# A change to a kernel

A Trainium2 kernel in Tile for eight cores. Each change is traced through the code before it is run; then its result is given, and at the end why.

## The inputs

From the reference program:

~~~python
D_MODEL = 1024
BATCH = 1
SEQ = 1024
DEPTH = 1
CHUNK = 64
N_MIXERS = 2
D_FF = 2816
N_Q_HEADS = 16
N_KV_HEADS = 4
HEAD_DIM = 64
GQA_GROUP = N_Q_HEADS // N_KV_HEADS
Q_DIM = N_Q_HEADS * HEAD_DIM
KV_DIM = N_KV_HEADS * HEAD_DIM
QKV_DIM = Q_DIM + 2 * KV_DIM
WINDOW = 128
WINDOW_CHUNKS = WINDOW // CHUNK
N_PREV_CHUNKS = WINDOW_CHUNKS - 1
KEY_SPAN = WINDOW_CHUNKS * CHUNK
EXPAND = 2
D_INNER = EXPAND * D_MODEL
SSM_HEAD_DIM = 64
SSM_HEADS = D_INNER // SSM_HEAD_DIM
SSM_GROUPS = 8
HEADS_PER_GROUP = SSM_HEADS // SSM_GROUPS
D_STATE = 128
CONV_WIDTH = 4
CONV_DIM = D_INNER + 2 * SSM_GROUPS * D_STATE
IN_PROJ_DIM = D_INNER + CONV_DIM + SSM_HEADS
DT_MIN = 0.001
DT_MAX = 0.1
NORM_EPS = 1e-6
kernel_name = "hybrid_swa_sink_mamba2_macaron"
~~~

The reference program's inputs, by name, type and shape, before any split over the cores:

~~~text
x: bfloat16 [1, 1024, 1024]
ffn1_norm: bfloat16 [1, 1024]
ffn1_w_gate: bfloat16 [1, 1024, 2816]
ffn1_w_up: bfloat16 [1, 1024, 2816]
ffn1_w_down: bfloat16 [1, 2816, 1024]
mix_norm: bfloat16 [1, 1024]
ffn2_norm: bfloat16 [1, 1024]
ffn2_w_gate: bfloat16 [1, 1024, 2816]
ffn2_w_up: bfloat16 [1, 1024, 2816]
ffn2_w_down: bfloat16 [1, 2816, 1024]
attn_w_qkv: bfloat16 [1, 1024, 1536]
attn_b_qkv: bfloat16 [1, 1536]
attn_sinks: bfloat16 [1, 16]
attn_w_o: bfloat16 [1, 1024, 1024]
attn_b_o: bfloat16 [1, 1024]
ssm_w_in: bfloat16 [0, 1024, 6176]
ssm_conv_w: bfloat16 [0, 4, 4096]
ssm_conv_b: bfloat16 [0, 4096]
ssm_dt_bias: bfloat16 [0, 32]
ssm_a_log: bfloat16 [0, 32]
ssm_d: bfloat16 [0, 32]
ssm_norm: bfloat16 [0, 2048]
ssm_w_out: bfloat16 [0, 2048, 1024]
final_norm: bfloat16 [1024]
~~~

## The kernel

This version passes the check below.

~~~python
import ml_dtypes
import numpy as np
import concourse.bass as bass
from concourse import mybir
from concourse.libnrt import (
    PhysicalAddress,
    get_dma_mask_from_physical,
    logical_to_physical_core_id,
)
F32 = mybir.dt.float32
F16 = mybir.dt.float16
BF16 = mybir.dt.bfloat16
ALU = mybir.AluOpType
ACTF = mybir.ActivationFunctionType
AX = mybir.AxisListType
POOL = mybir.EngineType.Pool
ORDERED = {POOL, mybir.EngineType.PE, mybir.EngineType.DVE, mybir.EngineType.Activation}
P = 128
D = 1024
KT = 8
FS = 1408
CH = [256, 384, 384, 384]
CH0 = [0, 256, 640, 1024]
NEG = -1.0e30
ASCALE = 1.0 / 16.0
def input_shard_spec():
    return {
        "ffn1_w_gate": (None, None, "hbm"),
        "ffn1_w_up": (None, None, "hbm"),
        "ffn1_w_down": (None, "hbm", None),
        "ffn2_w_gate": (None, None, "hbm"),
        "ffn2_w_up": (None, None, "hbm"),
        "ffn2_w_down": (None, "hbm", None),
        "attn_w_o": (None, "hbm", None),
        "attn_sinks": (None, "hbm"),
    }
def kernel(tc, ins, outs):
    nc = tc.nc
    out = outs[0]
    mask_np = np.zeros((8, P), ml_dtypes.bfloat16)
    mask_np[0:2, 0:64] = NEG
    mask_dram = nc.inline_tensor(mask_np, name="first_chunk_mask")
    ident_dram = nc.inline_tensor(np.eye(P, dtype=np.float16), name="ident16")
    from contextlib import ExitStack
    with ExitStack() as es:
        cst = es.enter_context(tc.sbuf_pool(name="cst", bufs=1))
        wp = es.enter_context(tc.sbuf_pool(name="wp", bufs=1))
        ap = es.enter_context(tc.sbuf_pool(name="ap", bufs=1))
        sp = es.enter_context(tc.sbuf_pool(name="sp", bufs=2))
        sgp = es.enter_context(tc.sbuf_pool(name="sgp", bufs=4))
        acc = es.enter_context(tc.psum_pool(name="acc", bufs=6))
        yps = es.enter_context(tc.psum_pool(name="yps", bufs=1))
        es.enter_context(tc.manual_schedule(engines=ORDERED))
        ident = cst.tile([P, P], F16, name="ident")
        rows1 = cst.tile([8, P], BF16, name="rows1")
        nc.scalar.dma_start(out=rows1[:], in_=ins["ffn1_norm"][0].rearrange("(k p) -> k p", p=P))
        nc.scalar.dma_start(out=ident[:], in_=ident_dram[:])
        nc.scalar.preload_act_table(ACTF.Exp)
        stream = []
        def after(d, other, reason):
            tc.add_manual_dep(
                d.ins, other.ins.name, mybir.DependencyInfo(mybir.DependencyClass.Sync, mybir.DependencyReason.DATA), reason=reason
            )
        def wload(dst, src, depth=3, gate=None):
            d = nc.sync.dma_start(out=dst, in_=src)
            if len(stream) >= depth:
                after(d, stream[-depth], "short weight queue")
            if gate is not None:
                after(d, gate, "the exchange goes first")
            stream.append(d)
        pid_s = nc.sync.partition_id()
        x_sb = [ap.tile([P, D], BF16, name=f"x{b}") for b in range(2)]
        def load_x(b):
            nc.sync.dma_start(out=x_sb[b][:], in_=ins["x"][0][bass.ds((pid_s // 2) * P + b * 512, P), :])
        load_x(0)
        def load_gu(n, c, depth=3):
            wg = wp.tile([P, KT, CH[c]], BF16, name=f"wg_{n}_{c}", tag=f"wg{c}")
            wu = wp.tile([P, KT, CH[c]], BF16, name=f"wu_{n}_{c}", tag=f"wu{c}")
            ks = 4 if c == 0 else 2
            for k in range(0, KT, ks):
                for t, s in ((wg, "gate"), (wu, "up")):
                    src = ins[f"ffn{n}_w_{s}"][0].rearrange("(k p) f -> p k f", p=P)
                    wload(t[:, k : k + ks, :], src[:, k : k + ks, CH0[c] : CH0[c] + CH[c]], depth)
            if n == 1 and c == 0:
                load_x(1)
            return wg, wu
        def load_wd(n, depth=3):
            tiles = [wp.tile([P, 2 if f < 10 else 1, D], BF16, name=f"wd_{n}_{f}", tag=f"wd{f}") for f in range(0, 11, 2)]
            src = ins[f"ffn{n}_w_down"][0].rearrange("(k p) d -> p k d", p=P)
            for sl in H:
                for i, t in enumerate(tiles):
                    wload(t[:, :, sl], src[:, 2 * i : min(2 * i + 2, 11), sl], depth)
            return [tiles[f // 2][:, f % 2, :] for f in range(11)]
        H = [slice(0, 512), slice(512, 1024)]
        gu1 = [load_gu(1, c, 5) for c in range(4)]
        wd1 = load_wd(1, 5)
        hb_s = pid_s % 2
        wqkv = ins["attn_w_qkv"][0].rearrange("(k p) f -> p k f", p=P)
        wk = wp.tile([P, KT, P], BF16, name="wk")
        wv = wp.tile([P, KT, P], BF16, name="wv")
        wq = wp.tile([P, KT, 512], BF16, name="wq")
        wo = wp.tile([P, 4, D], BF16, name="wo")
        boB = cst.tile([P, D], BF16, name="boB")
        fnB = cst.tile([P, D], BF16, name="fnB")
        def load_attn(gate):
            wload(wv[:], wqkv[:, :, bass.ds(hb_s * 128 + 1280, 128)], gate=gate)
            wload(wk[:], wqkv[:, :, bass.ds(hb_s * 128 + 1024, 128)])
            for k in range(0, 8, 2):
                wload(wq[:, k : k + 2, :], wqkv[:, k : k + 2, bass.ds(hb_s * 512, 512)])
            wload(boB[:], ins["attn_b_o"][:, :].to_broadcast([P, D]))
            wosrc = ins["attn_w_o"][0].rearrange("(k p) d -> p k d", p=P)
            for k in range(4):
                wload(wo[:, k, :], wosrc[:, k, :])
        def load_ffn2():
            gu = [load_gu(2, c) for c in range(4)]
            wd = load_wd(2)
            wload(fnB[:], ins["final_norm"][None, :].to_broadcast([P, D]))
            return gu, wd
        warm_w = cst.tile([P, 512], BF16, name="warm_w")
        nc.vector.memset(warm_w[:], 0.0)
        def keep_warm(n):
            wps = acc.tile([P, 512], F32, name="wps", tag="acc")
            for i in range(n):
                nc.tensor.matmul(wps[:], warm_w[:, 0:P], warm_w[:], start=True, stop=True)
        keep_warm(16)
        ident_b = cst.tile([P, P], BF16, name="ident_b")
        nc.vector.tensor_copy(ident_b[:], ident[:])
        mhalf = cst.tile([P, 1], F32, name="mhalf")
        nc.vector.memset(mhalf[:], -0.5)
        cols = cst.tile([P, 32], F32, name="cols")
        cols1 = cst.tile([P, 8], F32, name="cols1")
        cols_ps = acc.tile([P, 32], BF16, name="cols_ps", tag="acc")
        nc.tensor.transpose(cols_ps[:, 0:8], rows1[:], ident_b[0:8, 0:8])
        nc.vector.tensor_copy(cols1[:], cols_ps[:, 0:8])
        rows = cst.tile([32, P], BF16, name="rows")
        bvB = cst.tile([P, P], BF16, name="bvB")
        sinkB = cst.tile([P, 8], BF16, name="sinkB")
        maskr = cst.tile([1, P], BF16, name="maskr")
        ones = cst.tile([1, 64], BF16, name="ones")
        nsink = cst.tile([P, 8], F32, name="nsink")
        sinkf = cst.tile([P, 8], F32, name="sinkf")
        def load_consts():
            pid_g = nc.gpsimd.partition_id()
            hb_g = pid_g % 2
            bq = ins["attn_b_qkv"]
            nc.gpsimd.memset(rows[:], 0.0)
            nc.gpsimd.dma_start(out=rows[8:16, :], in_=ins["mix_norm"][0].rearrange("(k p) -> k p", p=P))
            nc.gpsimd.dma_start(out=rows[16:24, :], in_=ins["ffn2_norm"][0].rearrange("(k p) -> k p", p=P))
            nc.gpsimd.dma_start(out=rows[0:4, :], in_=bq[0][bass.ds(hb_g * 512, 512)].rearrange("(k p) -> k p", p=P))
            nc.gpsimd.dma_start(out=rows[4:5, :], in_=bq[:, bass.ds(hb_g * 128 + 1024, 128)])
            nc.gpsimd.dma_start(out=bvB[:], in_=bq[:, bass.ds(hb_g * 128 + 1280, 128)].to_broadcast([P, P]))
            nc.gpsimd.dma_start(out=sinkB[:], in_=ins["attn_sinks"][:, :].to_broadcast([P, 8]))
            nc.gpsimd.dma_start(out=maskr[:], in_=mask_dram[bass.ds(pid_g, 1), :])
            nc.gpsimd.memset(ones[:], 1.0)
        def prep_consts():
            cps = acc.tile([P, 32], BF16, name="cps", tag="acc")
            nc.tensor.transpose(cps[:, 0:24], rows[0:24, :], ident_b[0:24, 0:24])
            nc.vector.tensor_copy(cols[:, 0:24], cps[:, 0:24])
            nc.vector.tensor_scalar(nsink[:], sinkB[:], -1.0, None, op0=ALU.mult)
            nc.vector.tensor_copy(sinkf[:], sinkB[:])
        def sumsq(x_t, halves=((0, 512), (512, 512))):
            ss = sp.tile([P, 2], F32, name="ss", tag="ss")
            for i, (a, n) in enumerate(halves):
                junk = sp.tile([P, n], F16, name="junk", tag="junk")
                nc.scalar.activation(junk[:], x_t[:, a : a + n], ACTF.Square, scale=1.0 / 32.0, accum_out=ss[:, i : i + 1])
            return ss
        def rstd_of(ss, n):
            r = sp.tile([P, 1], F32, name="rstd", tag="rstd")
            nc.gpsimd.tensor_scalar(ss[:, 0:1], ss[:, 0:1], 1e-6, None, op0=ALU.add)
            if n == 2:
                nc.gpsimd.tensor_tensor(ss[:, 0:1], ss[:, 0:1], ss[:, 1:2], op=ALU.add)
            nc.gpsimd.tensor_tensor(r[:], ss[:, 0:1], mhalf[:], op=ALU.pow)
            return r
        def normalize(x_t, r):
            hn = sp.tile([P, D], F16, name="hn", tag="hn")
            nc.vector.tensor_scalar(hn[:, 0:512], x_t[:, 0:512], r[:], None, op0=ALU.mult)
            nc.scalar.activation(hn[:, 512:1024], x_t[:, 512:1024], ACTF.Copy, scale=r[:])
            return hn
        def to_T(hn, wc, widx, dst, split=True):
            for a, n in ((0, 4), (4, 2), (6, 2)):
                tp = acc.tile([P, n, P], F16, name="tp", tag="acc")
                for k in range(n):
                    nc.tensor.transpose(tp[:, k, :], hn[:, (a + k) * P : (a + k + 1) * P], ident[:])
                if a < 4 or (a == 4 and split):
                    nc.vector.tensor_tensor(
                        dst[:, a : a + n, :], tp[:], wc[:, widx + a : widx + a + n].unsqueeze(2).to_broadcast([P, n, P]), op=ALU.mult
                    )
                else:
                    for k in range(n):
                        nc.scalar.activation(dst[:, a + k, :], tp[:, k, :], ACTF.Copy, scale=wc[:, widx + a + k : widx + a + k + 1])
        CI = [(c, fi) for c in range(4) for fi in range(CH[c] // P)]
        def gate_up(wgu, f, hT, act):
            c, fi = CI[f]
            gu = acc.tile([P, 2, P], F32, name="gu", tag="acc")
            for j, w in enumerate(wgu[c]):
                for k in range(KT):
                    nc.tensor.matmul(gu[:, j, :], w[:, k, fi * P : (fi + 1) * P], hT[:, k, :], start=(k == 0), stop=(k == KT - 1))
            th = sgp.tile([P, P], F32, name="th", tag="th")
            nc.scalar.activation(th[:], gu[:, 0, :], ACTF.Tanh, scale=0.5)
            vv = sgp.tile([P, P], F32, name="vv", tag="vv")
            nc.vector.scalar_tensor_tensor(vv[:], th[:], 1.0, gu[:, 0, :], op0=ALU.add, op1=ALU.mult)
            nc.vector.scalar_tensor_tensor(act[:, f, :], gu[:, 1, :], 0.5 * ASCALE, vv[:], op0=ALU.mult, op1=ALU.mult)
        def new_y():
            return [yps.tile([P, 512], F32, name=f"y{hf}", tag=f"y{hf}") for hf in range(2)]
        def down(y, hf, act, wd, fs=range(11)):
            for f in fs:
                nc.tensor.matmul(y[hf][:], act[:, f, :], wd[f][:, H[hf]], start=(f == 0), stop=(f == 10))
        class Exchange:
            def __init__(self, key, y, base, mul):
                self.key, self.y, self.base, self.mul = key, y, base, mul
                self.ys = sp.tile([P, D], F16, name="ys", tag="ys")
                self.xr = sp.tile([P, D], F32, name="xr", tag="xr")
                self.xn = ap.tile([P, D], F32, name="xn%d%d" % key, tag="x%d%d" % (key[0] % 2, key[1]))
                self.ss = sp.tile([P, 2], F32, name="ss", tag="ss")
            def evict(self, hf, eng):
                if eng is nc.scalar:
                    return nc.scalar.activation(self.ys[:, H[hf]], self.y[hf][:], ACTF.Copy)
                return nc.vector.tensor_copy(self.ys[:, H[hf]], self.y[hf][:])
            def send(self):
                dst = yrecv[self.key]
                for arm in arms():
                    pa = phys(arm, (arm.logical % 8) ^ 1)
                    for hf in range(2):
                        cc.remote_dma(
                            dst[:, H[hf]],
                            self.ys[:, H[hf]],
                            remote_sem=sem_y[self.key][hf],
                            pid=pa.pnc,
                            routing_id=pa.rid,
                            dma_engine_mask=mask_of(arm, pa),
                        )
            def base_add(self, hf):
                nc.vector.scalar_tensor_tensor(
                    self.xr[:, H[hf]], self.y[hf][:], self.mul, self.base[:, H[hf]], op0=ALU.mult, op1=ALU.add
                )
            def merge(self, hf):
                dst = yrecv[self.key]
                cc.wait_inc(sem_y[self.key][hf], 16, acquire=[dst[:, H[hf]]])
                nc.vector.scalar_tensor_tensor(
                    self.xn[:, H[hf]], dst[:, H[hf]], self.mul, self.xr[:, H[hf]], op0=ALU.mult, op1=ALU.add
                )
                junk = sp.tile([P, 512], F16, name="junk", tag="junk")
                nc.scalar.activation(junk[:], self.xn[:, H[hf]], ACTF.Square, scale=1.0 / 32.0, accum_out=self.ss[:, hf : hf + 1])
            def rstd(self):
                return rstd_of(self.ss, 2)
        MF = 0.5 / ASCALE
        hT1 = [ap.tile([P, KT, P], F16, name=f"hT1_{b}") for b in range(2)]
        act1 = [ap.tile([P, 11, P], F16, name=f"act1_{b}", tag=f"act{b}") for b in range(2)]
        r0 = rstd_of(sumsq(x_sb[0]), 2)
        hn0 = normalize(x_sb[0], r0)
        to_T(hn0, cols1, 0, hT1[0])
        r1 = rstd_of(sumsq(x_sb[1]), 2)
        gate_up(gu1, 0, hT1[0], act1[0])
        hn1 = normalize(x_sb[1], r1)
        gate_up(gu1, 1, hT1[0], act1[0])
        to_T(hn1, cols1, 0, hT1[1])
        load_consts()
        yrecv = {(s, b): ap.tile([P, D], F16, name=f"yr_{s}_{b}") for s in (1, 2, 3) for b in range(2)}
        hx_recv = [ap.tile([P, 2, P], F16, name=f"hx_recv{b}") for b in range(2)]
        hx_send = [ap.tile([P, 2, P], F16, name=f"hx_send{b}") for b in range(2)]
        gath = [ap.tile([P, 3, D], BF16, name=f"gath{b}") for b in range(2)]
        for b in range(2):
            nc.gpsimd.memset(hx_send[b][0:64, 1, :], 0.0)
            nc.gpsimd.memset(gath[b][:], 0.0)
        cc = es.enter_context(
            tc.collective(
                replica_groups=[list(range(8))],
                shared_outs=[t[:] for t in yrecv.values()] + [h[:] for h in hx_recv] + [g[:] for g in gath],
                sems=18,
            )
        )
        sem_y = {k: cc.sems[2 * i : 2 * i + 2] for i, k in enumerate(yrecv)}
        sem_h = cc.sems[12:14]
        sem_g = [[cc.sems[14]] * 3, cc.sems[15:18]]
        def phys(arm, r):
            base = arm.logical - arm.logical % 8
            return PhysicalAddress.from_phys(logical_to_physical_core_id(base + r, arm.node_id_4, trn_type="TRN2"))
        def mask_of(arm, pa):
            return get_dma_mask_from_physical(arm.pa.phys, pa.phys)
        def mask8(arm, pa):
            m = mask_of(arm, pa)
            return sum(1 << i for i in [i for i in range(16) if m >> i & 1][:8])
        def arms():
            return tc.SwitchCoreId([POOL], n=512)
        def halo_send(b):
            for arm in arms():
                rk = arm.logical % 8
                pa = phys(arm, (rk + 2) % 8)
                m = mask8(arm, pa)
                if rk < 6:
                    cc.remote_dma(hx_recv[b][:], hx_send[b][:], remote_sem=sem_h[b], pid=pa.pnc, routing_id=pa.rid, dma_engine_mask=m)
                elif b == 0:
                    for o in range(2):
                        cc.remote_dma(hx_recv[o][:], hx_send[0][:], remote_sem=sem_h[o], pid=pa.pnc, routing_id=pa.rid, dma_engine_mask=m)
        qT = [ap.tile([P, 4, P], F16, name=f"qT{b}") for b in range(2)]
        kT = [ap.tile([P, 2, 192], F16, name=f"kT{b}") for b in range(2)]
        vP = [[ap.tile([P, P], F16, name=f"vP{b}{i}") for i in range(2)] for b in range(2)]
        hT2 = [ap.tile([P, KT, P], F16, name=f"hT2_{b}") for b in range(2)]
        def kv(b):
            h = hT2[b]
            kp = acc.tile([P, P], F32, name="kp", tag="acc")
            vp = acc.tile([P, P], F32, name="vp", tag="acc")
            for k in range(KT):
                nc.tensor.matmul(vp[:], h[:, k, :], wv[:, k, :], start=(k == 0), stop=(k == KT - 1))
            for k in range(KT):
                nc.tensor.matmul(kp[:], wk[:, k, :], h[:, k, :], start=(k == 0), stop=(k == KT - 1))
            nc.vector.tensor_tensor(hx_send[b][64:128, 1, :], vp[64:128, :], bvB[64:128, :], op=ALU.add)
            lo, hi = slice(0, 64), slice(64, 128)
            nc.scalar.activation(kT[b][lo, 0, 64:192], kp[lo, :], ACTF.Identity, bias=cols[lo, 4:5])
            nc.scalar.activation(kT[b][hi, 1, 64:192], kp[hi, :], ACTF.Identity, bias=cols[hi, 4:5])
            nc.vector.tensor_copy(kT[b][hi, 0, 64:192], kT[b][lo, 0, 64:192])
            nc.vector.tensor_copy(kT[b][lo, 1, 64:192], kT[b][hi, 1, 64:192])
            nc.vector.tensor_copy(hx_send[b][:, 0, :].rearrange("p (v t) -> p v t", v=2), kT[b][:, :, 128:192])
            halo_send(b)
            nc.vector.tensor_tensor(vP[b][1][:], vp[:], bvB[:], op=ALU.add)
            nc.vector.tensor_tensor(vP[b][0][64:128, :], vp[0:64, :], bvB[0:64, :], op=ALU.add)
        def q_proj(b, split=True):
            h = hT2[b]
            for jp in range(2):
                qp = acc.tile([P, 2, P], F32, name="qp", tag="acc")
                for j in range(2):
                    for k in range(KT):
                        nc.tensor.matmul(
                            qp[:, j, :], wq[:, k, (2 * jp + j) * P : (2 * jp + j + 1) * P], h[:, k, :], start=(k == 0), stop=(k == KT - 1)
                        )
                for j in (2 * jp, 2 * jp + 1):
                    if jp == 0 or not split:
                        nc.scalar.activation(qT[b][:, j, :], qp[:, j - 2 * jp, :], ACTF.Identity, bias=cols[:, j : j + 1])
                    else:
                        nc.vector.tensor_scalar(qT[b][:, j, :], qp[:, j - 2, :], cols[:, j : j + 1], None, op0=ALU.add)
        def halo_in(b):
            cc.wait_inc(sem_h[b], 8, acquire=[hx_recv[b][:]])
            nc.vector.tensor_copy(kT[b][:, :, 0:64], hx_recv[b][:, 0, :].rearrange("p (v t) -> p v t", v=2))
            nc.vector.tensor_copy(vP[b][0][0:64, :], hx_recv[b][64:128, 1, :])
        def scores(b):
            sc = [acc.tile([P, 4, P], F32, name=f"sc{e}", tag="acc") for e in range(2)]
            for e in range(2):
                rs = slice(e * 64, e * 64 + 64)
                for jj in range(4):
                    for i in range(2):
                        nc.tensor.matmul(
                            sc[e][i * 64 : i * 64 + 64, jj, :],
                            qT[b][rs, jj, i * 64 : i * 64 + 64],
                            kT[b][rs, jj // 2, i * 64 : i * 64 + P],
                            start=True,
                            stop=(b + i > 0),
                        )
                        if b + i == 0:
                            nc.tensor.matmul(sc[e][0:64, jj, :], ones[:], maskr[:], start=False, stop=True)
            return sc
        def softmax_tiles():
            pr = sp.tile([P, 2, 4, P], F16, name="pr", tag="pr")
            return [pr] + [sp.tile([P, 2, 4], F32, name=n, tag=n) for n in ("mx", "nm", "sm", "st", "ri")]
        def softmax(sc, sfx, e):
            pr, mx, nm, sm, st, ri = sfx
            sk = [t[:].rearrange("p (j e) -> p e j", e=2) for t in (nsink, sinkf)]
            nc.vector.tensor_reduce(mx[:, e, :], sc[e][:], axis=AX.X, op=ALU.max)
            nc.vector.scalar_tensor_tensor(nm[:, e], mx[:, e], -0.125, sk[0][:, e], op0=ALU.mult, op1=ALU.min)
            nc.vector.tensor_tensor(st[:, e], nm[:, e], sk[1][:, e], op=ALU.add)
            for jj in range(4):
                nc.scalar.activation(
                    pr[:, e, jj, :], sc[e][:, jj, :], ACTF.Exp, bias=nm[:, e, jj : jj + 1], scale=0.125, accum_out=sm[:, e, jj : jj + 1]
                )
            nc.scalar.activation(st[:, e], st[:, e], ACTF.Exp)
        def softmax_scale(sfx, e):
            pr, mx, nm, sm, st, ri = sfx
            nc.vector.tensor_tensor(ri[:, e], sm[:, e], st[:, e], op=ALU.add)
            nc.vector.reciprocal(ri[:, e], ri[:, e])
            for jj in range(4):
                nc.vector.tensor_scalar(pr[:, e, jj, :], pr[:, e, jj, :], ri[:, e, jj : jj + 1], None, op0=ALU.mult)
        def p_transpose(pr, pt, e):
            pt_ps = acc.tile([P, 4, P], F16, name="pt_ps", tag="acc")
            for jj in range(4):
                nc.tensor.transpose(pt_ps[:, jj, :], pr[:, e, jj, :], ident[:])
            nc.scalar.activation(pt[:, e], pt_ps[:], ACTF.Copy)
        def pv(b, pt, between=None):
            oT = sp.tile([P, 4, P], F16, name="oT", tag="oT")
            for jp in range(2):
                op = acc.tile([P, 2, P], F32, name="op", tag="acc")
                for e in range(2):
                    for j in range(2):
                        for i in range(2):
                            nc.tensor.matmul(
                                op[e * 64 : e * 64 + 64, j, i * 64 : i * 64 + 64],
                                vP[b][i][:, jp * 64 : jp * 64 + 64],
                                pt[:, e, 2 * jp + j, i * 64 : i * 64 + 64],
                                start=True,
                                stop=True,
                            )
                if jp == 0:
                    nc.vector.tensor_copy(oT[:, 0:2], op[:])
                    if between is not None:
                        between()
                else:
                    nc.scalar.activation(oT[:, 2:4], op[:], ACTF.Copy)
            return oT
        def w_o(y, hf, oT):
            for j in range(4):
                nc.tensor.matmul(y[hf][:], oT[:, j, :], wo[:, j, H[hf]], start=(j == 0), stop=(j == 3))
        def add_bo(x):
            nc.vector.tensor_tensor(x[:], x[:], boB[:], op=ALU.add)
        def final(b, ex, queues):
            xf = sp.tile([P, D], F32, name="xf", tag="xr")
            fo = ap.tile([P, D], BF16, name=f"fo{b}")
            for hf in range(2):
                nc.vector.tensor_tensor(xf[:, H[hf]], ex.xn[:, H[hf]], fnB[:, H[hf]], op=ALU.mult)
            r = ex.rstd()
            nc.vector.tensor_scalar(fo[:, H[0]], xf[:, H[0]], r[:], None, op0=ALU.mult)
            nc.scalar.activation(fo[:, H[1]], xf[:, H[1]], ACTF.Copy, scale=r[:])
            for arm in arms():
                rk = arm.logical % 8
                pa = phys(arm, 0)
                sl = H[rk % 2]
                if rk // 2 > 0:
                    cc.remote_dma(
                        gath[b][:, rk // 2 - 1, sl],
                        fo[:, sl],
                        remote_sem=sem_g[b][rk // 2 - 1],
                        pid=pa.pnc,
                        routing_id=pa.rid,
                        dma_engine_mask=mask8(arm, pa),
                    )
                if rk == 0:
                    if b == 0:
                        cc.wait_inc(sem_g[b][0], 48, acquire=[gath[b][:]])
                    else:
                        for g in range(3):
                            cc.wait_inc(sem_g[b][g], 16, acquire=[gath[b][:, g, :]])
            ov = out[0].rearrange("(b g p) d -> b p g d", b=2, p=P)[b]
            queues[0].dma_start(out=ov[:, 0, :], in_=fo[:])
            if b == 0:
                queues[1].dma_start(out=ov[:, 1:4, :], in_=gath[b][:])
            else:
                for g in range(3):
                    queues[1 + g].dma_start(out=ov[:, 1 + g, :], in_=gath[b][:, g, :])
        def g1(b, *fs):
            for f in fs:
                gate_up(gu1, f, hT1[b], act1[b])
        g1(0, 2, 3, 4)
        prep_consts()
        g1(1, 0)
        g1(0, 5, 6, 7)
        g1(1, 1)
        g1(0, 8, 9, 10)
        y = new_y()
        ex = Exchange((1, 0), y, x_sb[0], MF)
        down(y, 0, act1[0], wd1)
        ex.evict(0, nc.scalar)
        g1(1, 2)
        ex.base_add(0)
        down(y, 1, act1[0], wd1)
        last = ex.evict(1, nc.vector)
        load_attn(last)
        gu2, wd2 = load_ffn2()
        ex.send()
        ex.base_add(1)
        ex.merge(0)
        ex.merge(1)
        r = ex.rstd()
        g1(1, 3, 4, 5)
        hn = normalize(ex.xn, r)
        g1(1, 6, 7)
        to_T(hn, cols, 8, hT2[0])
        g1(1, 8)
        x1 = [ex.xn, None]
        kv(0)
        q_proj(0)
        g1(1, 9)
        add_bo(x1[0])
        halo_in(0)
        g1(1, 10)
        sc = scores(0)
        sfx = softmax_tiles()
        y = new_y()
        ex11 = Exchange((1, 1), y, x_sb[1], MF)
        softmax(sc, sfx, 0)
        softmax(sc, sfx, 1)
        down(y, 0, act1[1], wd1)
        softmax_scale(sfx, 0)
        ex11.evict(0, nc.scalar)
        softmax_scale(sfx, 1)
        pt = sp.tile([P, 2, 4, P], F16, name="pt", tag="pt")
        down(y, 1, act1[1], wd1, range(0, 4))
        p_transpose(sfx[0], pt, 0)
        down(y, 1, act1[1], wd1, range(4, 8))
        ex11.base_add(0)
        p_transpose(sfx[0], pt, 1)
        down(y, 1, act1[1], wd1, range(8, 11))
        ex11.evict(1, nc.scalar)
        ex11.send()
        oT = pv(0, pt)
        ex11.base_add(1)
        y = new_y()
        ex20 = Exchange((2, 0), y, x1[0], 1.0)
        ex11.merge(0)
        w_o(y, 0, oT)
        ex20.evict(0, nc.scalar)
        ex11.merge(1)
        w_o(y, 1, oT)
        ex20.evict(1, nc.scalar)
        r = ex11.rstd()
        ex20.send()
        ex20.base_add(0)
        hn = normalize(ex11.xn, r)
        ex20.base_add(1)
        x1[1] = ex11.xn
        to_T(hn, cols, 8, hT2[1])
        ex20.merge(0)
        ex20.merge(1)
        r = ex20.rstd()
        kv(1)
        hn = normalize(ex20.xn, r)
        q_proj(1, False)
        hT3 = [ap.tile([P, KT, P], F16, name=f"hT3_{b}", tag=f"hT2_{b}") for b in range(2)]
        act2 = [ap.tile([P, 11, P], F16, name=f"act2_{b}", tag=f"act{b}") for b in range(2)]
        to_T(hn, cols, 16, hT3[0])
        halo_in(1)
        def g2(b, *fs):
            for f in fs:
                gate_up(gu2, f, hT3[b], act2[b])
        g2(0, 0)
        sc = scores(1)
        sfx = softmax_tiles()
        softmax(sc, sfx, 0)
        g2(0, 1)
        softmax(sc, sfx, 1)
        g2(0, 2, 3)
        softmax_scale(sfx, 0)
        g2(0, 4)
        softmax_scale(sfx, 1)
        g2(0, 5)
        add_bo(x1[1])
        g2(0, 6)
        pt = sp.tile([P, 2, 4, P], F16, name="pt", tag="pt")
        p_transpose(sfx[0], pt, 0)
        p_transpose(sfx[0], pt, 1)
        g2(0, 7)
        oT = pv(1, pt)
        g2(0, 8)
        y = new_y()
        ex21 = Exchange((2, 1), y, x1[1], 1.0)
        w_o(y, 0, oT)
        ex21.evict(0, nc.scalar)
        w_o(y, 1, oT)
        ex21.evict(1, nc.vector)
        ex21.send()
        ex21.base_add(0)
        ex21.base_add(1)
        g2(0, 9, 10)
        ex21.merge(0)
        ex21.merge(1)
        r = ex21.rstd()
        y = new_y()
        ex30 = Exchange((3, 0), y, ex20.xn, MF)
        down(y, 0, act2[0], wd2)
        hn = normalize(ex21.xn, r)
        ex30.evict(0, nc.scalar)
        ex30.base_add(0)
        down(y, 1, act2[0], wd2, range(0, 6))
        to_T(hn, cols, 16, hT3[1])
        down(y, 1, act2[0], wd2, range(6, 11))
        ex30.evict(1, nc.vector)
        ex30.send()
        ex30.base_add(1)
        g2(1, 0, 1, 2)
        ex30.merge(0)
        ex30.merge(1)
        g2(1, 3, 4)
        final(0, ex30, [nc.sync, nc.sync])
        g2(1, 5, 6, 7, 8, 9, 10)
        y = new_y()
        ex31 = Exchange((3, 1), y, ex21.xn, MF)
        down(y, 0, act2[1], wd2)
        ex31.evict(0, nc.scalar)
        ex31.base_add(0)
        down(y, 1, act2[1], wd2)
        ex31.evict(1, nc.vector)
        ex31.send()
        ex31.base_add(1)
        ex31.merge(0)
        ex31.merge(1)
        final(1, ex31, [nc.scalar, nc.sync, nc.scalar, nc.sync])
~~~

## The check

Each version is built for the chip and then run in the instruction-level simulator with its race detector on. The run must end, and the outputs must be finite and agree with the reference within bounds. A version can fail by a data race, a semaphore race, a deadlock, NaN or inf, wrong values, a read of memory that it has not written, or a refusal by the build. The simulator fills memory that was never written with NaN and refuses most reads of bytes that still belong to an earlier tile. Tile gives a tile its slot at its first write; tiles of one tag take their slots in the order in which the code first writes them, while other ready work may be reordered; a deadlock over slots is found when the kernel is built. The race detector takes semaphore waits and drains, with what follows from them, as order. Queue order serves between TensorE's matmuls and transposes, except in the row-tile case below; on another engine it does not order a compute instruction's write after an earlier compute instruction's read, whatever the distance. It also counts as data races, when nothing orders them, two engines on one PSUM bank and 32-partition quadrant, reads included; two matmuls from different row tiles of one tiling mode into one bank and quadrant; and two Pool instructions in which different Q7 cores both read or both write the same 16 partitions, the cores being counted from each operand's start partition. A wait on an engine's compute instruction covers its earlier compute instructions. Most reads of SBUF or PSUM bytes last written under another tensor's name are refused, padding included.

## Change 1, to the kernel above

~~~diff
--- before.py
+++ after.py
@@ -70,9 +70,11 @@
             stream.append(d)
         pid_s = nc.sync.partition_id()
         x_sb = [ap.tile([P, D], BF16, name=f"x{b}") for b in range(2)]
-        def load_x(b):
-            nc.sync.dma_start(out=x_sb[b][:], in_=ins["x"][0][bass.ds((pid_s // 2) * P + b * 512, P), :])
-        load_x(0)
+        def load_x(b, sl):
+            nc.sync.dma_start(out=x_sb[b][:, sl], in_=ins["x"][0][bass.ds((pid_s // 2) * P + b * 512, P), sl])
+        H = [slice(0, 512), slice(512, 1024)]
+        for sl in H:
+            load_x(0, sl)
         def load_gu(n, c, depth=3):
             wg = wp.tile([P, KT, CH[c]], BF16, name=f"wg_{n}_{c}", tag=f"wg{c}")
             wu = wp.tile([P, KT, CH[c]], BF16, name=f"wu_{n}_{c}", tag=f"wu{c}")
@@ -82,7 +84,7 @@
                     src = ins[f"ffn{n}_w_{s}"][0].rearrange("(k p) f -> p k f", p=P)
                     wload(t[:, k : k + ks, :], src[:, k : k + ks, CH0[c] : CH0[c] + CH[c]], depth)
             if n == 1 and c == 0:
-                load_x(1)
+                load_x(1, slice(0, 1024))
             return wg, wu
         def load_wd(n, depth=3):
             tiles = [wp.tile([P, 2 if f < 10 else 1, D], BF16, name=f"wd_{n}_{f}", tag=f"wd{f}") for f in range(0, 11, 2)]
@@ -91,7 +93,6 @@
                 for i, t in enumerate(tiles):
                     wload(t[:, :, sl], src[:, 2 * i : min(2 * i + 2, 11), sl], depth)
             return [tiles[f // 2][:, f % 2, :] for f in range(11)]
-        H = [slice(0, 512), slice(512, 1024)]
         gu1 = [load_gu(1, c, 5) for c in range(4)]
         wd1 = load_wd(1, 5)
         hb_s = pid_s % 2
@@ -122,7 +123,7 @@
             wps = acc.tile([P, 512], F32, name="wps", tag="acc")
             for i in range(n):
                 nc.tensor.matmul(wps[:], warm_w[:, 0:P], warm_w[:], start=True, stop=True)
-        keep_warm(16)
+        keep_warm(5)
         ident_b = cst.tile([P, P], BF16, name="ident_b")
         nc.vector.tensor_copy(ident_b[:], ident[:])
         mhalf = cst.tile([P, 1], F32, name="mhalf")
@@ -132,6 +133,7 @@
         cols_ps = acc.tile([P, 32], BF16, name="cols_ps", tag="acc")
         nc.tensor.transpose(cols_ps[:, 0:8], rows1[:], ident_b[0:8, 0:8])
         nc.vector.tensor_copy(cols1[:], cols_ps[:, 0:8])
+        keep_warm(8)
         rows = cst.tile([32, P], BF16, name="rows")
         bvB = cst.tile([P, P], BF16, name="bvB")
         sinkB = cst.tile([P, 8], BF16, name="sinkB")
@@ -167,8 +169,8 @@
         def rstd_of(ss, n):
             r = sp.tile([P, 1], F32, name="rstd", tag="rstd")
             nc.gpsimd.tensor_scalar(ss[:, 0:1], ss[:, 0:1], 1e-6, None, op0=ALU.add)
-            if n == 2:
-                nc.gpsimd.tensor_tensor(ss[:, 0:1], ss[:, 0:1], ss[:, 1:2], op=ALU.add)
+            for i in range(1, n):
+                nc.gpsimd.tensor_tensor(ss[:, 0:1], ss[:, 0:1], ss[:, i : i + 1], op=ALU.add)
             nc.gpsimd.tensor_tensor(r[:], ss[:, 0:1], mhalf[:], op=ALU.pow)
             return r
         def normalize(x_t, r):
@@ -202,47 +204,46 @@
             nc.vector.scalar_tensor_tensor(act[:, f, :], gu[:, 1, :], 0.5 * ASCALE, vv[:], op0=ALU.mult, op1=ALU.mult)
         def new_y():
             return [yps.tile([P, 512], F32, name=f"y{hf}", tag=f"y{hf}") for hf in range(2)]
-        def down(y, hf, act, wd, fs=range(11)):
+        def down(y, i, act, wd, fs=range(11), pieces=H):
             for f in fs:
-                nc.tensor.matmul(y[hf][:], act[:, f, :], wd[f][:, H[hf]], start=(f == 0), stop=(f == 10))
+                nc.tensor.matmul(y[i][:], act[:, f, :], wd[f][:, pieces[i]], start=(f == 0), stop=(f == 10))
         class Exchange:
-            def __init__(self, key, y, base, mul):
-                self.key, self.y, self.base, self.mul = key, y, base, mul
+            def __init__(self, key, y, base, mul, pieces=H):
+                self.key, self.y, self.base, self.mul, self.pieces = key, y, base, mul, pieces
                 self.ys = sp.tile([P, D], F16, name="ys", tag="ys")
                 self.xr = sp.tile([P, D], F32, name="xr", tag="xr")
                 self.xn = ap.tile([P, D], F32, name="xn%d%d" % key, tag="x%d%d" % (key[0] % 2, key[1]))
-                self.ss = sp.tile([P, 2], F32, name="ss", tag="ss")
-            def evict(self, hf, eng):
+                self.ss = sp.tile([P, len(pieces)], F32, name="ss", tag="ss")
+            def evict(self, i, eng):
+                sl = self.pieces[i]
                 if eng is nc.scalar:
-                    return nc.scalar.activation(self.ys[:, H[hf]], self.y[hf][:], ACTF.Copy)
-                return nc.vector.tensor_copy(self.ys[:, H[hf]], self.y[hf][:])
+                    return nc.scalar.activation(self.ys[:, sl], self.y[i][:], ACTF.Copy)
+                return nc.vector.tensor_copy(self.ys[:, sl], self.y[i][:])
             def send(self):
                 dst = yrecv[self.key]
                 for arm in arms():
                     pa = phys(arm, (arm.logical % 8) ^ 1)
-                    for hf in range(2):
+                    for i, sl in enumerate(self.pieces):
                         cc.remote_dma(
-                            dst[:, H[hf]],
-                            self.ys[:, H[hf]],
-                            remote_sem=sem_y[self.key][hf],
+                            dst[:, sl],
+                            self.ys[:, sl],
+                            remote_sem=sem_y[self.key][i],
                             pid=pa.pnc,
                             routing_id=pa.rid,
                             dma_engine_mask=mask_of(arm, pa),
                         )
-            def base_add(self, hf):
-                nc.vector.scalar_tensor_tensor(
-                    self.xr[:, H[hf]], self.y[hf][:], self.mul, self.base[:, H[hf]], op0=ALU.mult, op1=ALU.add
-                )
-            def merge(self, hf):
+            def base_add(self, i):
+                sl = self.pieces[i]
+                nc.vector.scalar_tensor_tensor(self.xr[:, sl], self.y[i][:], self.mul, self.base[:, sl], op0=ALU.mult, op1=ALU.add)
+            def merge(self, i):
+                sl = self.pieces[i]
                 dst = yrecv[self.key]
-                cc.wait_inc(sem_y[self.key][hf], 16, acquire=[dst[:, H[hf]]])
-                nc.vector.scalar_tensor_tensor(
-                    self.xn[:, H[hf]], dst[:, H[hf]], self.mul, self.xr[:, H[hf]], op0=ALU.mult, op1=ALU.add
-                )
+                cc.wait_inc(sem_y[self.key][i], 16, acquire=[dst[:, sl]])
+                nc.vector.scalar_tensor_tensor(self.xn[:, sl], dst[:, sl], self.mul, self.xr[:, sl], op0=ALU.mult, op1=ALU.add)
                 junk = sp.tile([P, 512], F16, name="junk", tag="junk")
-                nc.scalar.activation(junk[:], self.xn[:, H[hf]], ACTF.Square, scale=1.0 / 32.0, accum_out=self.ss[:, hf : hf + 1])
+                nc.scalar.activation(junk[:, 0 : sl.stop - sl.start], self.xn[:, sl], ACTF.Square, scale=1.0 / 32.0, accum_out=self.ss[:, i : i + 1])
             def rstd(self):
-                return rstd_of(self.ss, 2)
+                return rstd_of(self.ss, len(self.pieces))
         MF = 0.5 / ASCALE
         hT1 = [ap.tile([P, KT, P], F16, name=f"hT1_{b}") for b in range(2)]
         act1 = [ap.tile([P, 11, P], F16, name=f"act1_{b}", tag=f"act{b}") for b in range(2)]
@@ -266,12 +267,13 @@
             tc.collective(
                 replica_groups=[list(range(8))],
                 shared_outs=[t[:] for t in yrecv.values()] + [h[:] for h in hx_recv] + [g[:] for g in gath],
-                sems=18,
+                sems=19,
             )
         )
         sem_y = {k: cc.sems[2 * i : 2 * i + 2] for i, k in enumerate(yrecv)}
         sem_h = cc.sems[12:14]
         sem_g = [[cc.sems[14]] * 3, cc.sems[15:18]]
+        sem_y[(3, 1)] = list(sem_y[(3, 1)]) + [cc.sems[18]]
         def phys(arm, r):
             base = arm.logical - arm.logical % 8
             return PhysicalAddress.from_phys(logical_to_physical_core_id(base + r, arm.node_id_4, trn_type="TRN2"))
@@ -312,6 +314,8 @@
             nc.vector.tensor_copy(kT[b][lo, 1, 64:192], kT[b][hi, 1, 64:192])
             nc.vector.tensor_copy(hx_send[b][:, 0, :].rearrange("p (v t) -> p v t", v=2), kT[b][:, :, 128:192])
             halo_send(b)
+            return vp
+        def v_pairs(b, vp):
             nc.vector.tensor_tensor(vP[b][1][:], vp[:], bvB[:], op=ALU.add)
             nc.vector.tensor_tensor(vP[b][0][64:128, :], vp[0:64, :], bvB[0:64, :], op=ALU.add)
         def q_proj(b, split=True):
@@ -332,36 +336,38 @@
             cc.wait_inc(sem_h[b], 8, acquire=[hx_recv[b][:]])
             nc.vector.tensor_copy(kT[b][:, :, 0:64], hx_recv[b][:, 0, :].rearrange("p (v t) -> p v t", v=2))
             nc.vector.tensor_copy(vP[b][0][0:64, :], hx_recv[b][64:128, 1, :])
-        def scores(b):
-            sc = [acc.tile([P, 4, P], F32, name=f"sc{e}", tag="acc") for e in range(2)]
-            for e in range(2):
-                rs = slice(e * 64, e * 64 + 64)
+        def scores(b, e):
+            sc = acc.tile([P, 4, P], F32, name=f"sc{e}", tag="acc")
+            rs = slice(e * 64, e * 64 + 64)
+            for i in (1, 0):
                 for jj in range(4):
-                    for i in range(2):
-                        nc.tensor.matmul(
-                            sc[e][i * 64 : i * 64 + 64, jj, :],
-                            qT[b][rs, jj, i * 64 : i * 64 + 64],
-                            kT[b][rs, jj // 2, i * 64 : i * 64 + P],
-                            start=True,
-                            stop=(b + i > 0),
-                        )
-                        if b + i == 0:
-                            nc.tensor.matmul(sc[e][0:64, jj, :], ones[:], maskr[:], start=False, stop=True)
+                    nc.tensor.matmul(
+                        sc[i * 64 : i * 64 + 64, jj, :],
+                        qT[b][rs, jj, i * 64 : i * 64 + 64],
+                        kT[b][rs, jj // 2, i * 64 : i * 64 + P],
+                        start=True,
+                        stop=(b + i > 0),
+                    )
+                    if b + i == 0:
+                        nc.tensor.matmul(sc[0:64, jj, :], ones[:], maskr[:], start=False, stop=True)
             return sc
         def softmax_tiles():
             pr = sp.tile([P, 2, 4, P], F16, name="pr", tag="pr")
             return [pr] + [sp.tile([P, 2, 4], F32, name=n, tag=n) for n in ("mx", "nm", "sm", "st", "ri")]
-        def softmax(sc, sfx, e):
+        def row_max(sc, sfx, e):
             pr, mx, nm, sm, st, ri = sfx
             sk = [t[:].rearrange("p (j e) -> p e j", e=2) for t in (nsink, sinkf)]
-            nc.vector.tensor_reduce(mx[:, e, :], sc[e][:], axis=AX.X, op=ALU.max)
+            nc.vector.tensor_reduce(mx[:, e, :], sc[:], axis=AX.X, op=ALU.max)
             nc.vector.scalar_tensor_tensor(nm[:, e], mx[:, e], -0.125, sk[0][:, e], op0=ALU.mult, op1=ALU.min)
             nc.vector.tensor_tensor(st[:, e], nm[:, e], sk[1][:, e], op=ALU.add)
-            for jj in range(4):
+        def exps(sc, sfx, e, jjs=range(4)):
+            pr, mx, nm, sm, st, ri = sfx
+            for jj in jjs:
                 nc.scalar.activation(
-                    pr[:, e, jj, :], sc[e][:, jj, :], ACTF.Exp, bias=nm[:, e, jj : jj + 1], scale=0.125, accum_out=sm[:, e, jj : jj + 1]
+                    pr[:, e, jj, :], sc[:, jj, :], ACTF.Exp, bias=nm[:, e, jj : jj + 1], scale=0.125, accum_out=sm[:, e, jj : jj + 1]
                 )
-            nc.scalar.activation(st[:, e], st[:, e], ACTF.Exp)
+            if jjs[-1] == 3:
+                nc.scalar.activation(st[:, e], st[:, e], ACTF.Exp)
         def softmax_scale(sfx, e):
             pr, mx, nm, sm, st, ri = sfx
             nc.vector.tensor_tensor(ri[:, e], sm[:, e], st[:, e], op=ALU.add)
@@ -399,14 +405,13 @@
                 nc.tensor.matmul(y[hf][:], oT[:, j, :], wo[:, j, H[hf]], start=(j == 0), stop=(j == 3))
         def add_bo(x):
             nc.vector.tensor_tensor(x[:], x[:], boB[:], op=ALU.add)
-        def final(b, ex, queues):
-            xf = sp.tile([P, D], F32, name="xf", tag="xr")
+        def final(b, ex, queues, xf):
             fo = ap.tile([P, D], BF16, name=f"fo{b}")
-            for hf in range(2):
-                nc.vector.tensor_tensor(xf[:, H[hf]], ex.xn[:, H[hf]], fnB[:, H[hf]], op=ALU.mult)
+            for sl in ex.pieces[1:] if b else ex.pieces:
+                nc.vector.tensor_tensor(xf[:, sl], ex.xn[:, sl], fnB[:, sl], op=ALU.mult)
             r = ex.rstd()
-            nc.vector.tensor_scalar(fo[:, H[0]], xf[:, H[0]], r[:], None, op0=ALU.mult)
-            nc.scalar.activation(fo[:, H[1]], xf[:, H[1]], ACTF.Copy, scale=r[:])
+            nc.vector.tensor_scalar(fo[:, 0:640], xf[:, 0:640], r[:], None, op0=ALU.mult)
+            nc.scalar.activation(fo[:, 640:1024], xf[:, 640:1024], ACTF.Copy, scale=r[:])
             for arm in arms():
                 rk = arm.logical % 8
                 pa = phys(arm, 0)
@@ -437,9 +442,9 @@
             for f in fs:
                 gate_up(gu1, f, hT1[b], act1[b])
         g1(0, 2, 3, 4)
-        prep_consts()
         g1(1, 0)
         g1(0, 5, 6, 7)
+        prep_consts()
         g1(1, 1)
         g1(0, 8, 9, 10)
         y = new_y()
@@ -463,29 +468,33 @@
         to_T(hn, cols, 8, hT2[0])
         g1(1, 8)
         x1 = [ex.xn, None]
-        kv(0)
+        vp = kv(0)
         q_proj(0)
-        g1(1, 9)
-        add_bo(x1[0])
+        v_pairs(0, vp)
         halo_in(0)
-        g1(1, 10)
-        sc = scores(0)
+        g1(1, 9, 10)
         sfx = softmax_tiles()
         y = new_y()
         ex11 = Exchange((1, 1), y, x_sb[1], MF)
-        softmax(sc, sfx, 0)
-        softmax(sc, sfx, 1)
-        down(y, 0, act1[1], wd1)
+        sc0 = scores(0, 0)
+        row_max(sc0, sfx, 0)
+        exps(sc0, sfx, 0)
+        down(y, 0, act1[1], wd1, range(0, 5))
+        sc1 = scores(0, 1)
+        row_max(sc1, sfx, 1)
+        exps(sc1, sfx, 1)
+        down(y, 0, act1[1], wd1, range(5, 11))
         softmax_scale(sfx, 0)
         ex11.evict(0, nc.scalar)
         softmax_scale(sfx, 1)
         pt = sp.tile([P, 2, 4, P], F16, name="pt", tag="pt")
-        down(y, 1, act1[1], wd1, range(0, 4))
+        down(y, 1, act1[1], wd1, range(0, 5))
         p_transpose(sfx[0], pt, 0)
-        down(y, 1, act1[1], wd1, range(4, 8))
+        down(y, 1, act1[1], wd1, range(5, 9))
         ex11.base_add(0)
+        add_bo(x1[0])
         p_transpose(sfx[0], pt, 1)
-        down(y, 1, act1[1], wd1, range(8, 11))
+        down(y, 1, act1[1], wd1, range(9, 11))
         ex11.evict(1, nc.scalar)
         ex11.send()
         oT = pv(0, pt)
@@ -494,46 +503,53 @@
         ex20 = Exchange((2, 0), y, x1[0], 1.0)
         ex11.merge(0)
         w_o(y, 0, oT)
-        ex20.evict(0, nc.scalar)
         ex11.merge(1)
+        ex20.evict(0, nc.vector)
         w_o(y, 1, oT)
-        ex20.evict(1, nc.scalar)
+        ex20.evict(1, nc.vector)
         r = ex11.rstd()
         ex20.send()
+        hn = normalize(ex11.xn, r)
         ex20.base_add(0)
-        hn = normalize(ex11.xn, r)
-        ex20.base_add(1)
         x1[1] = ex11.xn
         to_T(hn, cols, 8, hT2[1])
+        ex20.base_add(1)
         ex20.merge(0)
         ex20.merge(1)
         r = ex20.rstd()
-        kv(1)
+        vp = kv(1)
         hn = normalize(ex20.xn, r)
         q_proj(1, False)
         hT3 = [ap.tile([P, KT, P], F16, name=f"hT3_{b}", tag=f"hT2_{b}") for b in range(2)]
         act2 = [ap.tile([P, 11, P], F16, name=f"act2_{b}", tag=f"act{b}") for b in range(2)]
         to_T(hn, cols, 16, hT3[0])
+        v_pairs(1, vp)
         halo_in(1)
         def g2(b, *fs):
             for f in fs:
                 gate_up(gu2, f, hT3[b], act2[b])
         g2(0, 0)
-        sc = scores(1)
         sfx = softmax_tiles()
-        softmax(sc, sfx, 0)
+        sc0 = scores(1, 0)
+        row_max(sc0, sfx, 0)
         g2(0, 1)
-        softmax(sc, sfx, 1)
-        g2(0, 2, 3)
+        sc1 = scores(1, 1)
+        exps(sc0, sfx, 0, (0, 1))
+        row_max(sc1, sfx, 1)
+        g2(0, 2)
+        exps(sc0, sfx, 0, (2, 3))
+        g2(0, 3)
+        exps(sc1, sfx, 1, (0, 1))
         softmax_scale(sfx, 0)
         g2(0, 4)
-        softmax_scale(sfx, 1)
+        exps(sc1, sfx, 1, (2, 3))
         g2(0, 5)
-        add_bo(x1[1])
-        g2(0, 6)
         pt = sp.tile([P, 2, 4, P], F16, name="pt", tag="pt")
         p_transpose(sfx[0], pt, 0)
+        softmax_scale(sfx, 1)
+        g2(0, 6)
         p_transpose(sfx[0], pt, 1)
+        add_bo(x1[1])
         g2(0, 7)
         oT = pv(1, pt)
         g2(0, 8)
@@ -542,12 +558,13 @@
         w_o(y, 0, oT)
         ex21.evict(0, nc.scalar)
         w_o(y, 1, oT)
-        ex21.evict(1, nc.vector)
+        ex21.evict(1, nc.scalar)
         ex21.send()
         ex21.base_add(0)
+        g2(0, 9)
         ex21.base_add(1)
-        g2(0, 9, 10)
         ex21.merge(0)
+        g2(0, 10)
         ex21.merge(1)
         r = ex21.rstd()
         y = new_y()
@@ -559,24 +576,33 @@
         down(y, 1, act2[0], wd2, range(0, 6))
         to_T(hn, cols, 16, hT3[1])
         down(y, 1, act2[0], wd2, range(6, 11))
-        ex30.evict(1, nc.vector)
+        ex30.evict(1, nc.scalar)
         ex30.send()
         ex30.base_add(1)
         g2(1, 0, 1, 2)
         ex30.merge(0)
         ex30.merge(1)
         g2(1, 3, 4)
-        final(0, ex30, [nc.sync, nc.sync])
+        xf = sp.tile([P, D], F32, name="xf", tag="xr")
+        final(0, ex30, [nc.sync, nc.sync], xf)
         g2(1, 5, 6, 7, 8, 9, 10)
-        y = new_y()
-        ex31 = Exchange((3, 1), y, ex21.xn, MF)
-        down(y, 0, act2[1], wd2)
+        Q = [slice(0, 512), slice(512, 768), slice(768, 1024)]
+        y = [yps.tile([P, 512], F32, name="yf0", tag="y0")]
+        y += [acc.tile([P, 256], F32, name=f"yf{i}", tag="acc") for i in (1, 2)]
+        ex31 = Exchange((3, 1), y, ex21.xn, MF, Q)
+        xf = sp.tile([P, D], F32, name="xf", tag="xr")
+        down(y, 0, act2[1], wd2, pieces=Q)
         ex31.evict(0, nc.scalar)
         ex31.base_add(0)
-        down(y, 1, act2[1], wd2)
-        ex31.evict(1, nc.vector)
+        down(y, 1, act2[1], wd2, pieces=Q)
+        ex31.evict(1, nc.scalar)
+        ex31.base_add(1)
+        down(y, 2, act2[1], wd2, pieces=Q)
+        ex31.merge(0)
+        ex31.evict(2, nc.scalar)
         ex31.send()
-        ex31.base_add(1)
-        ex31.merge(0)
+        nc.vector.tensor_tensor(xf[:, Q[0]], ex31.xn[:, Q[0]], fnB[:, Q[0]], op=ALU.mult)
+        ex31.base_add(2)
         ex31.merge(1)
-        final(1, ex31, [nc.scalar, nc.sync, nc.scalar, nc.sync])
+        ex31.merge(2)
+        final(1, ex31, [nc.scalar, nc.sync, nc.scalar, nc.sync], xf)
~~~

### Trace

1. The diff, hunk by hunk.
   - `load_x` takes a column slice. x0 arrives as two DMAs and x1 as one. `H` moves up.
   - `keep_warm(16)` becomes 5, and a later `keep_warm(8)` adds one more `acc` tile.
   - `rstd_of` loops over `range(1, n)`.
   - `down`, `Exchange`, `evict`, `send`, `base_add` and `merge` take `pieces`; `ss` is `[P, len(pieces)]`.
   - `sems=19`; `sem_y[(3, 1)]` gains `cc.sems[18]`.
   - `kv` returns `vp`, and its two vP writes move to `v_pairs`.
   - `scores` works per e with i in (1, 0); `softmax` splits into `row_max` and `exps`.
   - `final` takes `xf` and splits fo at column 640.
   - `prep_consts`, `add_bo`, some evicts, base_adds and merges move.
   - The tail uses `Q` of 512, 256 and 256 columns, y tiles in y0 and two `acc` slots, and a new order of merge and send.

2. x halves: columns 0:512 and 512:1024 together cover all 1024 before `sumsq(x_sb[0])` reads them, and its two Squares read exactly these halves. `load_wd` uses `H` after its new definition. Closed.

3. Warm-up: the first `acc` writes are wps, cols_ps, wps, then tp. No engine reads wps, so its slot frees once the matmuls are done. `cols_ps` is read by the DVE copy to `cols1`, which nothing later on PE holds back. Closed.

4. `rstd_of` with n = 3 adds `ss[:, 1:2]` and then `ss[:, 2:3]` into `ss[:, 0:1]`. With n = 2 it is one add, as before. The three accumulators of ex31 are written by `merge(0)`, `merge(1)` and `merge(2)` before `ex.rstd()`. Each Square writes `junk[:, 0 : sl.stop - sl.start]`, 512 or 256 wide, matching its input. Closed.

5. Semaphores: six keys use indices 0 to 11, `sem_h` 12 and 13, `sem_g` 14 to 17, and the new one 18. With `sems=19`, index 18 exists and no other user has it. Each ex31 piece has its own semaphore and one sender, the core with rank `^ 1`. Waits of 16 go with `mask_of` as for the other exchanges. No two increments can be confused.

6. `v_pairs`: could the longer-lived vp starve `acc`? In block 1 the first writes are vp, kp, qp, qp, tp(4), tp(2), tp(2), seven tiles on six slots. Even if the seventh had to take vp's slot, PE would wait for DVE's `v_pairs(1, vp)`. Ahead of that on DVE are the evacuations of the first two tp tiles, which PE has already written. The third tp goes to ACT. No cycle. vP is complete before `pv`: `[1]` whole, `[0]` rows 64:128 here and rows 0:64 in `halo_in`.

7. `scores`: for i = 1 four matmuls write partitions 64:128, then for i = 0 partitions 0:64. Each `start=True` clears bits over its own quadrants only; the Trainium skill's page on PSUM says the bits and not the data are cleared. For b = 0, i = 0, each mask matmul directly follows its own score matmul, so its columns' bits are still set and it accumulates. The next jj uses other columns. The values stay.

8. `exps`: `range(4)[-1]` is 3 and `(2, 3)[-1]` is 3, while `(0, 1)[-1]` is 1, so the exponential of `st` runs once per e. In block 1 `softmax_scale(sfx, 0)` follows `exps(sc0, sfx, 0, (2, 3))`, and `softmax_scale(sfx, 1)` follows sc1's (2, 3). Both transposes follow their scale. Slots: sc0, gu, sc1, gu, gu, gu make six; the next gu needs the earliest released, and sc0's exps stand ahead of it on ACT. Closed.

9. Moved adds: `add_bo(x1[0])` stands before `ex20.base_add(0)`, and `add_bo(x1[1])` before `ex21.base_add(0)`. `prep_consts` still precedes the first `to_T(hn, cols, 8, ...)`. The evicts of ex20 on DVE follow `ex11.merge(1)`, whose own send is earlier in the code, so DVE is not held by a message its peer cannot yet send.

10. `xr` tag, two slots: the last first writes are ex30.xr, xf of `final(0)`, ex31.xr, xf of `final(1)`. The fourth starts while ex31.xr lives, but `final(0)`'s xf is last read earlier on DVE and ACT. xf's columns 0:512 are written by the separate `tensor_tensor`, and 512:1024 by the loop over `ex.pieces[1:]`. fo is covered by 0:640 and 640:1024. Closed.

11. Tail order. The lines are `down(y, 2, ...)`, `ex31.merge(0)`, `ex31.evict(2, nc.scalar)`, `ex31.send()`. Can `merge(0)` finish before the send? It begins with `cc.wait_inc(sem_y[self.key][i], 16, acquire=[dst[:, sl]])`, on semaphore index 10. The only increments of it come from the partner's `cc.remote_dma(... remote_sem=sem_y[self.key][0])`, inside the partner's `ex31.send()`.

12. Which engine runs the wait? In `final`, `cc.wait_inc` sits inside `arms()`, which is `tc.SwitchCoreId([POOL], n=512)`, a branch for Pool alone, beside `cc.remote_dma`. So both are Pool instructions. `ORDERED` includes POOL under `tc.manual_schedule`, so Pool keeps code order: the wait for semaphore 10, then the send.

13. By hand for ranks 0 and 1. Rank 0's Pool reaches the wait with semaphore 10 at 0 and stops; its piece 0 transfer stands behind it. Rank 1 runs the same code and stops at its own wait at 0, with its transfer behind it. Neither value can reach 16. Ranks 2 and 3, 4 and 5, 6 and 7 do the same.

14. Could an earlier transfer fill it? ex30 uses indices 8 and 9, and ex11 2 and 3; none touches 10. Is any other exchange in this order? ex, ex11, ex20, ex21 and ex30 all send before their merge, so the run reaches the tail. There is also a second hold: the Square of `merge(0)` on ACT precedes `evict(2, nc.scalar)`, so piece 2 could not leave before the wait either.

15. Weighing: the other places close, and no data race or unwritten read appeared ahead of the tail. The mutual wait between partner cores holds on every schedule that keeps Pool's code order. The forecast is a hang at `ex31.merge(0)`, with all four pairs waiting on semaphore 10.

Verdict before the run: it deadlocks (chance of passing: 4 in 100).

### Result

The version passed the check.

## Why change 1 passed

A near version was refused by the build:

~~~text
ValueError: I-233: Engine Pool is invalid for TensorScalarPtr instruction. Must be DVE. A scalar_tensor_tensor runs only on the Vector engine (DVE), and the compiler refuses the program. Use nc.vector.scalar_tensor_tensor
~~~

From that version to this one:

~~~diff
--- before.py
+++ after.py
@@ -170,7 +170,7 @@
             r = sp.tile([P, 1], F32, name="rstd", tag="rstd")
             nc.gpsimd.tensor_scalar(ss[:, 0:1], ss[:, 0:1], 1e-6, None, op0=ALU.add)
-            for i in range(1, n - 1):
+            for i in range(1, n):
                 nc.gpsimd.tensor_tensor(ss[:, 0:1], ss[:, 0:1], ss[:, i : i + 1], op=ALU.add)
-            nc.gpsimd.scalar_tensor_tensor(r[:], ss[:, n - 1 : n], ss[:, 0:1], mhalf[:], op0=ALU.add, op1=ALU.pow)
+            nc.gpsimd.tensor_tensor(r[:], ss[:, 0:1], mhalf[:], op=ALU.pow)
             return r
         def normalize(x_t, r):
~~~

The place most open to doubt is the tail: `ex31.merge(0)` stands before `ex31.evict(2, nc.scalar)` and `ex31.send()`, and `merge` opens with `cc.wait_inc(sem_y[self.key][i], 16, acquire=[dst[:, sl]])`. By the settled fact, that call only declares a coming count; it executes nothing and holds no engine. Later accesses to `dst[:, sl]` wait, here the `scalar_tensor_tensor` on VectorE and, through `xn`, the Square on ScalarE.

`remote_dma` reads `ys`, and piece 0's `ys` comes from `ex31.evict(0, nc.scalar)`, which precedes the merge. So each core's piece 0 can leave, and the partner's count arrives. ScalarE's Square then finishes and `evict(2, nc.scalar)` follows. Piece 2 has its own semaphore, `cc.sems[18]`, which `sems=19` provides.

The near version's message concerns another line, in `rstd_of`. There the last sum and the power were one `nc.gpsimd.scalar_tensor_tensor`, and the build states that this instruction "runs only on the Vector engine (DVE)". This version keeps `nc.gpsimd.tensor_tensor(r[:], ss[:, 0:1], mhalf[:], op=ALU.pow)` and extends the loop to `range(1, n)`, so all three sums of ex31 are added by instructions that the build accepted on Pool. That engine rule comes from the message.

On a chip. No chip run of this version is shown, and a pass in the simulator leaves that open.

The trace in hindsight. The forecast was wrong. Step 12 failed: from "both are Pool instructions" it took `cc.wait_inc` as a wait that Pool executes, on the evidence that `final` calls it inside `arms()`. Step 13's stopped Pools rest on that alone.

The argument printed in the call, `acquire=[dst[:, H[hf]]]` before and `acquire=[dst[:, sl]]` after, ties the wait to readers of a buffer, and `merge` calls it outside any Pool arm; that `send` reads only `ys` should have raised the question. That the call holds no engine is a settled fact of the tools, not something the lines spell out.

Step 14's second hold is real, since piece 2 does leave only after the Square, but it is no ground for a hang: the Square waits for the partner's piece 0, not piece 2, so ScalarE reaches `evict(2, nc.scalar)`. Step 11's order of lines is right but harmless. Step 9 holds: VectorE's merge does wait, and the `ys` of `ex11` that it waits for is written by ScalarE evicts earlier in the code, which need nothing from that merge. Step 4 checked the indices of the `rstd_of` loop but not whether its operations are legal on Pool, the point the near version failed on.

To carry over. When a merge moves ahead of its own send, find which instruction the declared count really holds, and follow only that one to the data being sent; and when a statistic on Pool is rewritten, check that each instruction is allowed on that engine.
